# A change to a kernel

A Trainium2 kernel in raw Bass. Each change is traced through the code before it is run; then its result is given, and at the end why.

## The inputs

From the reference program:

~~~python
D_MODEL = 2048
BATCH = 1
SEQ = 256
DEPTH = 1
HEAD_DIM = 128
MIX_WIDTH = D_MODEL
N_HEADS = MIX_WIDTH // HEAD_DIM
N_HEADS_MOBA = N_HEADS // 2
N_HEADS_DIL = N_HEADS - N_HEADS_MOBA
W_MOBA = N_HEADS_MOBA * HEAD_DIM
W_DIL = N_HEADS_DIL * HEAD_DIM
QKV_SPLITS = (W_MOBA, 2 * W_MOBA, 3 * W_MOBA, 3 * W_MOBA + W_DIL, 3 * W_MOBA + 2 * W_DIL)
ROT_DIM = HEAD_DIM // 4
ROPE_THETA = 500000.0
MOBA_BLOCK = 256
MOBA_TOPK = 3
MOBA_QCHUNK = 32
DIL_PAIRS = ((128, 1), (512, 4), (2048, 16))
DIL_BLOCK = 128
D_FF = 4 * D_MODEL
CONV_WIDTH = 3
RMS_EPS = 1e-6
SCALE = HEAD_DIM ** -0.5
NEG = -1e30
kernel_name = 'hymba_moba_dilated_convffn_block'
_drawn_inputs = setup_inputs
def setup_inputs(seed: int = 0) -> dict:
    key = jax.random.key(seed)
    ks = jax.random.split(key, 14)
    f32 = jnp.float32
    def nrm(k, shape, scale):
        return jax.random.normal(k, shape, f32) * scale
    def gain(k, n):
        return 1.0 + 0.02 * jax.random.normal(k, (DEPTH, n), f32)
    return {
        'x': jax.random.normal(ks[0], (BATCH, SEQ, D_MODEL), f32),
        'positions': jnp.broadcast_to(jnp.arange(SEQ, dtype=jnp.int32), (BATCH, SEQ)),
        'attn_pre_g': gain(ks[1], D_MODEL),
        'w_qkv': nrm(ks[2], (DEPTH, D_MODEL, 3 * MIX_WIDTH), D_MODEL ** -0.5),
        'moba_out_g': gain(ks[3], W_MOBA),
        'dil_out_g': gain(ks[4], W_DIL),
        'w_o': nrm(ks[5], (DEPTH, MIX_WIDTH, D_MODEL), MIX_WIDTH ** -0.5),
        'attn_post_g': gain(ks[6], D_MODEL),
        'ffn_pre_g': gain(ks[7], D_MODEL),
        'w_gate': nrm(ks[8], (DEPTH, D_MODEL, D_FF), D_MODEL ** -0.5),
        'w_up': nrm(ks[9], (DEPTH, D_MODEL, D_FF), D_MODEL ** -0.5),
        'conv_w': nrm(ks[10], (DEPTH, CONV_WIDTH, D_FF), CONV_WIDTH ** -0.5),
        'conv_b': nrm(ks[11], (DEPTH, D_FF), 0.01),
        'w_down': nrm(ks[12], (DEPTH, D_FF, D_MODEL), D_FF ** -0.5),
        'ffn_post_g': gain(ks[13], D_MODEL),
    }
def setup_inputs(seed=0):
    import zlib
    import numpy as np
    out = dict(_drawn_inputs(seed))
    spreads = {}
    factors = {'moba_out_g': 17.632,
     'dil_out_g': 16.813,
     'attn_post_g': 3.406,
     'ffn_pre_g': 3.417,
     'conv_b': 24.02,
     'ffn_post_g': 16.659}
    for name, (base, spread) in spreads.items():
        noise = np.random.default_rng([zlib.crc32(name.encode()), seed]).standard_normal(out[name].shape)
        drawn = base * np.exp(spread * noise) if base else spread * noise
        out[name] = __import__('jax').numpy.asarray(drawn.astype(out[name].dtype))
    for name, factor in factors.items():
        out[name] = (out[name] * factor).astype(out[name].dtype)
    return out
~~~

## The kernel

This version passes the check below. Parts that the changes do not touch are left out, as marked.

~~~python
from contextlib import ExitStack
import concourse.bass as bass
from concourse import mybir
ALU = mybir.AluOpType
ACT = mybir.ActivationFunctionType
AX_X = mybir.AxisListType.X
F32 = mybir.dt.float32
F32R = mybir.dt.float32r
I32 = mybir.dt.int32
P = 128
SEQ = 256
D = 2048
DFF = 4 * D
DH = 128
# ... lines 15 to 17 left out
TT = SEQ // P
KT = D // P
FT = DFF // P
CHUNK = 512
# ... lines 22 to 24 left out
UNIT = 1024
RING = 4
CHUNK_UNITS = KT // 2
QUAD_UNITS = 3 * CHUNK_UNITS
OUT_CHUNKS = D // CHUNK
O_START = QUADS * QUAD_UNITS
O_UNITS = OUT_CHUNKS * CHUNK_UNITS
F_START = O_START + O_UNITS
F_ITERS = DFF // CHUNK
F_UNITS = 2 * CHUNK_UNITS
D_START = F_START + F_ITERS * F_UNITS
D_UNITS = 8
D_ITERS = FT // 4
KEYS = 3 * P
SCALE = float(DH) ** -0.5
EPS = 1e-6
ROT = DH // 4
# ... lines 42 to 48 left out
class Chain:
    def __init__(self, eng, sem):
        self.eng, self.sem, self.base, self.n = eng, sem, 0, 0
    def link(self, ins):
        ins.then_inc(self.sem, 1)
        self.n += 1
    def settle(self):
        self.eng.wait_ge(self.sem, self.base + self.n)
# ... lines 57 to 65 left out
def layer_kernel(nc, x, positions, attn_pre_g, w_qkv, moba_dil_g, w_o, attn_post_g, ffn_pre_g,
                 w_gate, w_up, conv, w_down, ffn_post_g, identity, score_mask, key_count,
                 rope_cols, out):
    with ExitStack() as ctx:
        def sb(name, shape, dt=F32):
            return ctx.enter_context(nc.sbuf_tensor(name, shape, dt))
        def sem(name):
            return ctx.enter_context(nc.semaphore(name))
# ... lines 74 to 77 left out
        w_hi = [sb(f"w_hi{s}", [P, UNIT], F32R) for s in range(RING)]
        w_lo = [sb(f"w_lo{s}", [P, UNIT], F32R) for s in range(RING)]
        ident = sb("ident", [P, P])
        ones = sb("ones", [P, P])
        diag = sb("diag", [P, TT, P])
        post_g = sb("post_g", [P, D])
        ffn_g = sb("ffn_g", [P, D])
        cols = sb("cols", [P, 3 * KT])
        conv_c = sb("conv_c", [P, 4, FT])
        rope_c = sb("rope_c", [ROT, 2])
        wait_carrier = sb("wait_carrier", [ROT, 1])
        rope_cos = sb("rope_cos", [ROT, SEQ])
        rope_sin = sb("rope_sin", [ROT, SEQ])
        rms_bc = sb("rms_bc", [P, SEQ])
        group_bc = sb("group_bc", [P, SEQ])
        minus_half = sb("minus_half", [P, TT])
        sumsq = sb("sumsq", [P, TT])
        var = sb("var", [P, TT])
        rms_row = sb("rms_row", [P, TT])
        y_sumsq = sb("y_sumsq", [P, TT, OUT_CHUNKS])
# ... lines 98 to 104 left out
        def place(name, shape, dt=F32, at=None):
            if at is not None:
                plan["at"] = at
            size = 4
            for n in shape[1:]:
                size *= n
            t = nc.alloc_sbuf_tensor_at(name, shape, dt, offset=arena_at + plan["at"])
            plan["at"] += size
            assert plan["at"] <= ARENA, (name, plan["at"])
            return t
# ... lines 115 to 126 left out
        mask_t = place("mask_t", [P, 2, KEYS])
        count_t = place("count_t", [P, 2, KEYS])
# ... lines 129 to 132 left out
        y_gain = place("y_gain", [P, TT, D], at=48 * KIB)
        aT = place("aT", [P, FT, SEQ], at=0)
        gates = [place(f"gate{s}", [P, SEQ]) for s in range(2)]
        conv_acc = [place(f"conv_acc{s}", [P, SEQ]) for s in range(2)]
        act_g = place("act_g", [P, CT, SEQ])
        a_hi = [place(f"a_hi{s}", [P, 2, SEQ], F32R) for s in range(2)]
# ... lines 139 to 153 stand in the diff
        s_stage = [sem(f"stage_full{s}") for s in range(RING)]
        s_hi = sem("w_hi_ready")
        s_lo = sem("w_lo_ready")
        s_used = sem("unit_used")
# ... lines 158 to 162 left out
        s_var = sem("var_ready")
        s_rms = sem("rms_ready")
# ... lines 165 to 169 left out
        s_angle = sem("angles_ready")
        s_sin = sem("sines_ready")
        s_table = sem("rope_tables_ready")
# ... lines 173 to 190 left out
        s_y_sq = sem("y_squared")
        s_y_out = sem("y_evacuated")
        s_gate_out = sem("gate_evacuated")
        s_conv = sem("conv_ready")
        s_gelu = sem("gelu_ready")
        s_gelu_rms = sem("gelu_scaled")
# ... lines 197 to 202 stand in the diff
        s_store = sem("result_stored")
        s_dve = sem("dve_steps")
        s_pool = sem("pool_steps")
# ... lines 206 to 208 left out
        o_last = {c: max(m for m, (cc, _) in enumerate(o_units) if cc == c) for c in range(OUT_CHUNKS)}
# ... lines 210 to 212 left out
        TAIL_END = TAIL_UNITS + RING - 1
# ... lines 214 to 225 left out
        DOWN_DONE = D_START + D_ITERS * D_UNITS
        x_rows = x.rearrange("(t p) d -> p t d", p=P)
        out_rows = out.rearrange("(t p) d -> p t d", p=P)
# ... lines 229 to 235 left out
        def _(sp):
            def load(rnd, s, src, parts):
                wait_from(sp, s_lo, 4 * rnd + s - 3)
                dst = stage[s][:, :].rearrange("p (a n) -> p a n", a=parts)
                sp.dma_start(dst, src).then_inc(s_stage[s], 16)
            for h in range(2):
                for t in range(TT):
                    sp.dma_start(resid[:, t, h * (D // 2):(h + 1) * (D // 2)],
                                 x_rows[:, t, h * (D // 2):(h + 1) * (D // 2)]).then_inc(s_x[h], 16)
            def load_quad(i):
                for part in range(3):
                    col = (i // CHUNKS_PER_GROUP) * (3 * GROUP_W) + part * GROUP_W \
                        + (i % CHUNKS_PER_GROUP) * CHUNK
                    for kp in range(CHUNK_UNITS):
# ... lines 250 to 256 stand in the diff
            for m, (c, kp) in enumerate(o_units):
                load((O_START + m) // RING, m % RING,
                     o_rows[:, 2 * kp:2 * kp + 2, c * CHUNK:(c + 1) * CHUNK], 2)
            with sp.Fori(0, F_ITERS) as i:
                for n in range(F_UNITS):
                    rows = gate_rows if n < CHUNK_UNITS else up_rows
                    kp = n % CHUNK_UNITS
                    load(i * (F_UNITS // RING) + F_START // RING + n // RING, n % RING,
                         rows[:, 2 * kp:2 * kp + 2, bass.ds(i * CHUNK, CHUNK)], 2)
            with sp.Fori(0, D_ITERS) as i:
# ... lines 267 to 275 stand in the diff
        @block.scalar
# ... lines 277 to 291 stand in the diff
                nc.scalar.copy(w_hi[s][:, :], stage[s][:, :]).then_inc(s_hi, 1)
            def residual_high(b, done, gain):
                act.wait_ge(s_xT, done + b + 1)
                for kk in range(2):
                    k = 2 * b + kk
                    nc.scalar.activation(hT_hi[:, k, :], bank[4 + b % 4][:, kk * SEQ:(kk + 1) * SEQ],
                                         ACT.Copy, scale=cols[:, gain + k:gain + k + 1]).then_inc(s_hT_hi, 1)
            def residual_sumsq():
                for t in range(TT):
                    nc.scalar.activation(trash[:, t, :], resid[:, t, :], ACT.Square,
                                         accum_out=sumsq[:, t:t + 1]).then_inc(s_sumsq, 1)
            def attend(i, n, at):
                for h in range(CT):
# ... lines 305 to 310 left out
                    if n == at[h] + 6:
                        act.wait_ge(s_pT, g + 1)
                        nc.scalar.copy(pT[:, :], bank[O_BANK][:, 0:KEYS]).then_inc(s_pT_out, 1)
                    if n == at[h] + 7:
                        act.wait_ge(s_pv, g + 1)
                        nc.scalar.copy(oT[:, bass.ds(g, 1), :],
                                       bank[O_BANK][:, 0:SEQ]).then_inc(s_o_out, 1)
                        nc.scalar.activation(o_sq[:, :], bank[O_BANK][:, 0:SEQ],
                                             ACT.Square).then_inc(s_o_out, 1)
            def v_rows(i):
                act.wait_ge(s_used, v_done(i))
                for t in range(TT):
                    nc.scalar.activation(V[:, t, :], bank[V_BANK + t][:, :], ACT.Copy,
                                         scale=rms_row[:, t:t + 1]).then_inc(s_v_out, 1)
            def mix_high(half):
# ... lines 326 to 344 stand in the diff
                    attend(i, n, ATTEND_AT)
# ... lines 346 to 351 stand in the diff
            def y_squares(c, t, b, signal):
                wait_from(act, signal, c * TT + t)
                nc.scalar.activation(chunk_trash[:, :], bank[b][:, :], ACT.Square,
                                     accum_out=y_sumsq[:, t, c:c + 1]).then_inc(signal, 1)
            for m in range(O_UNITS):
                high_part((O_START + m) // RING, m % RING)
# ... lines 358 to 364 left out
                for c in range(OUT_CHUNKS - 1):
                    if m == min(o_last[c] + 4, O_UNITS - 1):
                        act.wait_ge(s_used, y_done(c))
                        for t in range(TT):
                            y_squares(c, t, 2 * c + t, s_y_sq)
# ... lines 370 to 376 stand in the diff
                y_squares(c, t, 2 * c + t, s_y_sq)
            def ffn_gelu(i, n):
                j = n - 12
                if not 0 <= j < CT:
                    return
                wait_from(act, s_up_out, i * CT)
                act.wait_ge(s_conv, i * CT + j + 1)
                nc.scalar.activation(act_g[:, j, :], conv_acc[j % 2][:, :],
                                     ACT.Gelu_apprx_tanh).then_inc(s_gelu, 1)
# ... lines 386 to 391 stand in the diff
                if n >= RING:
                    high_part((F_START + n) // RING, n % RING)
                ffn_gelu(0, n)
            with act.Fori(1, F_ITERS) as i:
                for n in range(F_UNITS):
                    high_part(i * (F_UNITS // RING) + F_START // RING + n // RING, n % RING)
                    ffn_gelu(i, n)
            def down(i):
                for n in range(D_UNITS):
                    if n % 4 == 0:
                        kk = n // 4
                        wait_from(act, s_used, i * D_UNITS + (D_START + n - 4)
                                  if not (isinstance(i, int) and i == 0) else 0)
                        if isinstance(i, int) and i == 0:
                            act.wait_ge(s_up_out, 4)
                        nc.scalar.copy(a_hi[kk][:, :, :],
                                       aT[:, bass.ds(i * 4 + 2 * kk, 2), :]).then_inc(s_a_hi, 1)
                    high_part(i * (D_UNITS // RING) + D_START // RING + n // RING, n % RING)
            down(0)
# ... lines 411 to 420 stand in the diff
            nc.gpsimd.memset(ones[:, :], 1.0).then_inc(s_ones, 1)
            nc.gpsimd.memset(minus_half[:, :], -0.5).then_inc(s_half, 1)
            pool.wait_ge(s_half, 1)
            def inverse_root(k, dst=rms_row):
                pool.wait_ge(s_var, k + 1)
                nc.gpsimd.tensor_tensor(dst[:, :], var[:, :], minus_half[:, :], ALU.pow).then_inc(s_rms, 1)
            inverse_root(0)
            pool.wait_ge(s_table, 1)
            def rotate(idx, t, h):
# ... lines 430 to 434 left out
                nc.gpsimd.tensor_tensor(t[0:ROT, h, :], t[0:ROT, h, :], sh[:, :], ALU.add).then_inc(s_rope, 1)
# ... lines 436 to 444 left out
            inverse_root(1, group_row)
            rotate_quad(QUADS - 1)
            inverse_root(2, group_row)
            inverse_root(3)
            inverse_root(4)
            def scale_gelu(i, j):
                pool.wait_ge(s_gelu, i * CT + j + 1)
                nc.gpsimd.tensor_tensor(act_g[:, j, :], act_g[:, j, :], rms_bc[:, :],
                                        ALU.mult).then_inc(s_gelu_rms, 1)
            pool.wait_ge(s_bc_copied, 4)
# ... lines 455 to 461 stand in the diff
            def low_part(rnd, s):
                dve.wait_ge(s_hi, 4 * rnd + s + 1)
                wait_from(dve, s_used, 4 * rnd + s - 3)
                nc.vector.tensor_tensor(w_lo[s][:, :], stage[s][:, :], w_hi[s][:, :].bitcast(F32),
                                        ALU.subtract).then_inc(s_lo, 1)
            def residual_low(b, done, gain):
                dve.wait_ge(s_hT_hi, done + 2 * b + 2)
                for kk in range(2):
                    k = 2 * b + kk
                    nc.vector.scalar_tensor_tensor(
                        out=hT_lo[:, k, :], in0=bank[4 + b % 4][:, kk * SEQ:(kk + 1) * SEQ],
                        scalar=cols[:, gain + k:gain + k + 1], in1=hT_hi[:, k, :].bitcast(F32),
                        op0=ALU.mult, op1=ALU.subtract).then_inc(s_hT_lo, 1)
            def mean_square(width):
                nc.vector.tensor_scalar(var[:, :], sumsq[:, :], 1.0 / width, EPS,
                                        ALU.mult, ALU.add).then_inc(s_var, 1)
            def diagonals(k, factor=rms_row):
                dve.wait_ge(s_rms, k + 1)
                for t in range(TT):
                    nc.vector.tensor_scalar(diag[:, t, :], ident[:, :], factor[:, t:t + 1], None,
                                            ALU.mult).then_inc(s_diag, 1)
            def keep_broadcast(k, dst, b):
                dve.wait_ge(s_bc, k + 1)
                nc.vector.tensor_copy(dst[:, :], bank[b][:, 0:SEQ]).then_inc(s_bc_copied, 1)
# ... lines 486 to 493 left out
            chain.link(nc.vector.tensor_scalar(turns[:, :], turns[:, :], ROUND_MAGIC, None, ALU.subtract))
            chain.settle()
            for part in TWO_PI_PARTS:
                chain.link(nc.vector.scalar_tensor_tensor(out=angle[:, :], in0=turns[:, :], scalar=-part,
                                                          in1=angle[:, :], op0=ALU.mult, op1=ALU.add))
                chain.settle()
            chain.link(nc.vector.tensor_scalar(angle[:, :], angle[:, :], PI, -PI, ALU.min, ALU.max))
            chain.settle()
            chain.link(nc.vector.scalar_tensor_tensor(out=cos_arg[:, :], in0=angle[:, :], scalar=-1.0,
                                                      in1=angle[:, :], op0=ALU.mult, op1=ALU.max))
# ... lines 504 to 513 stand in the diff
                    if n == at[h] + 4:
                        dve.wait_ge(s_score, g + 1)
                        chain.link(nc.vector.tensor_tensor(masked[:, :], bank[S_BANK][:, 0:KEYS],
                                                           mask_t[:, group, :], ALU.add))
                        chain.settle()
                        for t, (a, b) in enumerate(((0, P), (P, KEYS))):
                            chain.link(nc.vector.tensor_reduce(row_max[:, t:t + 1], masked[:, a:b], AX_X,
                                                               ALU.max))
                        chain.settle()
                        nc.vector.tensor_scalar(neg_max[:, :], row_max[:, :], -SCALE, None,
                                                ALU.mult).then_inc(s_max, 1)
                    if n == at[h] + 5:
# ... lines 526 to 534 left out
                        for t, (a, b) in enumerate(((0, P), (P, KEYS))):
                            nc.vector.tensor_scalar(probs[:, a:b], probs[:, a:b], rden[:, t:t + 1], None,
                                                    ALU.mult).then_inc(s_prob, 1)
            def take_head(i, part, h):
                t, b, done, left = ((qT, Q_BANK, q_done, s_q_out), (kT, K_BANK, k_done, s_k_out))[part]
                dve.wait_ge(s_used, done(i))
                wait_from(dve, s_score, i * CT + (h - CT + 1)
                          if not (isinstance(i, int) and i == 0) else 0)
                nc.vector.tensor_tensor(t[:, h, :], bank[b + h // 2][:, (h % 2) * SEQ:(h % 2 + 1) * SEQ],
                                        rms_bc[:, :], ALU.mult).then_inc(left, 1)
# ... lines 545 to 560 left out
            def mix_heads(half):
                for k in range(half * CT, (half + 1) * CT):
                    nc.vector.scalar_tensor_tensor(out=oT[:, k, :], in0=oT[:, k, :],
                                                   scalar=cols[:, 2 * KT + k:2 * KT + k + 1],
                                                   in1=group_bc[:, :], op0=ALU.mult,
                                                   op1=ALU.mult).then_inc(s_mix, 1)
            def mix_low(half):
                dve.wait_ge(s_mix_hi, half + 1)
                sl = slice(half * CT, (half + 1) * CT)
                nc.vector.tensor_tensor(mixT_lo[:, sl, :], oT[:, sl, :], mixT_hi[:, sl, :].bitcast(F32),
                                        ALU.subtract).then_inc(s_mix_lo, 1)
            def quad(i):
                first = isinstance(i, int) and i == 0
                last = isinstance(i, int) and i == QUADS - 1
                for n in range(QUAD_UNITS):
# ... lines 576 to 581 stand in the diff
                    if first and n == 10:
                        diagonals(0)
                    if first and n == 11:
                        keep_broadcast(0, rms_bc, S_BANK)
# ... lines 586 to 596 left out
                    if not first:
                        attend(i, n, ATTEND_AT, 1 if last else 0)
                    for h in range(CT):
                        if n == Q_AT[h]:
                            take_head(i, 0, h)
# ... lines 602 to 607 stand in the diff
            chain.leave(QUADS - 2)
            quad(QUADS - 1)
            def take_y(c, t, k):
                dve.wait_ge(s_y_sq, k + 1)
                nc.vector.tensor_tensor(y_gain[:, t, c * CHUNK:(c + 1) * CHUNK], bank[2 * c + t][:, :],
                                        post_g[:, c * CHUNK:(c + 1) * CHUNK], ALU.mult).then_inc(s_y_out, 1)
            dve.wait_ge(s_gain, 32)
            for m in range(O_UNITS):
                low_part((O_START + m) // RING, m % RING)
# ... lines 617 to 623 left out
                    mix_heads(3)
                    mix_low(2)
                    mix_low(3)
                for c in range(OUT_CHUNKS - 1):
# ... lines 628 to 643 stand in the diff
                    nc.vector.scalar_tensor_tensor(out=resid[:, t, cs], in0=y_gain[:, t, cs],
                                                   scalar=rms_row[:, t:t + 1], in1=resid[:, t, cs],
                                                   op0=ALU.mult, op1=ALU.add).then_inc(s_resid, 1)
            def take_gate(i, n):
# ... lines 648 to 654 left out
                dve.wait_ge(s_used, gate_done(i))
# ... lines 656 to 659 left out
                nc.vector.tensor_tensor(gate[:, :], bank[GATE_BANK + j // 2][:, (j % 2) * SEQ:(j % 2 + 1) * SEQ],
                                        rms_bc[:, :], ALU.mult).then_inc(s_gate_out, 1)
# ... lines 662 to 666 left out
                chain.settle()
                nc.vector.scalar_tensor_tensor(out=acc[:, 2:SEQ], in0=gate[:, 0:SEQ - 2], scalar=col(0),
                                               in1=acc[:, 2:SEQ], op0=ALU.mult, op1=ALU.add).then_inc(s_conv, 1)
            def take_up(i, n):
                j = n - 3
                if not 0 <= j < CT:
                    return
                dve.wait_ge(s_used, up_done(i))
                dve.wait_ge(s_gelu_rms, i * CT + j + 1)
                nc.vector.tensor_tensor(aT[:, bass.ds(i * CT + j, 1), :],
# ... lines 677 to 687 stand in the diff
                    dve.wait_ge(s_sumsq, 2 * TT)
                    mean_square(D)
                if n == 10:
# ... lines 691 to 695 left out
            with dve.Fori(1, F_ITERS) as i:
# ... lines 697 to 702 left out
            def down(i):
                for n in range(D_UNITS):
                    if n % 4 == 0:
                        kk = n // 4
                        dve.wait_ge(s_a_hi, i * 2 + kk + 1)
                        nc.vector.tensor_tensor(a_lo[kk][:, :, :], aT[:, bass.ds(i * 4 + 2 * kk, 2), :],
                                                a_hi[kk][:, :, :].bitcast(F32), ALU.subtract).then_inc(s_a_lo, 1)
                    low_part(i * (D_UNITS // RING) + D_START // RING + n // RING, n % RING)
                    if isinstance(i, int) and i == 0 and n == RING - 1:
                        for j in range(CT):
                            take_up(F_ITERS - 1, 3 + j)
# ... lines 714 to 736 stand in the diff
                if b >= 4:
                    pe.wait_ge(s_hT_lo, b_done + 2 * (b - 4) + 2)
                for kk in range(2):
                    for t in range(TT):
                        k = 2 * b + kk
                        ins = nc.tensor.transpose(bank[4 + b % 4][:, kk * SEQ + t * P:kk * SEQ + (t + 1) * P],
                                                  resid[:, t, k * P:(k + 1) * P], ident[:, :])
                ins.then_inc(s_xT, 1)
            def broadcast(k, b):
                pe.wait_ge(s_diag, (k + 1) * TT)
                for t in range(TT):
                    ins = nc.tensor.matmul(bank[b][:, t * P:(t + 1) * P], ones[:, :], diag[:, t, :],
                                           start=True, stop=True)
                ins.then_inc(s_bc, 1)
            def column_unit(rnd, s, kp, first_bank):
                pe.wait_ge(s_lo, 4 * rnd + s + 1)
                for kk in range(2):
                    k = 2 * kp + kk
                    for j in range(CT):
# ... lines 756 to 761 left out
                        ins = nc.tensor.matmul(o, w_lo[s][:, w], hT_hi[:, k, :], start=False,
                                               stop=(k == KT - 1), skip_group_check=True)
                ins.then_inc(s_used, 1)
            def row_unit(rnd, s, kp, banks, hi, lo, last):
                pe.wait_ge(s_lo, 4 * rnd + s + 1)
                for kk in range(2):
                    k = 2 * kp + kk
                    w = slice(kk * CHUNK, (kk + 1) * CHUNK)
                    for t in range(TT):
                        ts = slice(t * P, (t + 1) * P)
                        o = bank[banks + t][:, :]
                        nc.tensor.matmul(o, lo[:, k, ts], w_hi[s][:, w], start=(k == 0), stop=False,
                                         skip_group_check=True)
                        nc.tensor.matmul(o, hi[:, k, ts], w_lo[s][:, w], start=False, stop=False,
                                         skip_group_check=True)
                        ins = nc.tensor.matmul(o, hi[:, k, ts], w_hi[s][:, w], start=False, stop=last and kk == 1,
                                               skip_group_check=True)
                ins.then_inc(s_used, 1)
            def attend(i, n, at):
                for h in range(CT):
                    g = i * CT + (h - CT)
                    hs = slice(h * DH, (h + 1) * DH)
# ... lines 784 to 791 left out
                    if n == at[h] + 4:
                        pe.wait_ge(s_o_out, 2 * g + 2)
                        for t in range(TT):
                            ins = nc.tensor.matmul(bank[O_BANK][:, bass.ds(g * 2 + (SSQ_COL + t), 1)],
                                                   o_sq[:, t * P:(t + 1) * P], ones[:, 0:1],
                                                   start=True, stop=True)
                        ins.then_inc(s_ssq, 1)
                for h in range(CT):
                    g = i * CT + (h - CT)
                    if n == at[h]:
                        pe.wait_ge(s_rope, i * (2 * CT) + (h - CT + 1))
                        o = bank[S_BANK]
# ... lines 804 to 806 left out
                    if n == at[h] + 2:
                        pe.wait_ge(s_prob, 2 * g + 2)
                        for j in range(3):
# ... lines 810 to 816 stand in the diff
                last = isinstance(i, int) and i == QUADS - 1
                for n in range(QUAD_UNITS):
                    rnd, s, kp = i * (QUAD_UNITS // RING) + n // RING, n % RING, n % CHUNK_UNITS
                    if first and n < KT // 2:
                        pe.wait_ge(s_hT_lo, 2 * n + 2)
                    if not first and n == 0:
                        pe.wait_ge(s_q_out, i * CT)
                    if not first and n == CHUNK_UNITS:
                        pe.wait_ge(s_k_out, i * CT)
                    if n == 2 * CHUNK_UNITS:
                        if first:
                            pe.wait_ge(s_hT_lo, KT)
                        else:
                            pe.wait_ge(s_v_out, i * TT)
                    if n < 2 * CHUNK_UNITS:
# ... lines 832 to 839 stand in the diff
                        broadcast(1, O_BANK)
                    if last and n == 2:
# ... lines 842 to 851 stand in the diff
                quad(i)
            quad(QUADS - 1)
            pe.wait_ge(s_mix_lo, 2)
            pe.wait_ge(s_q_out, QUADS * CT)
            for m, (c, kp) in enumerate(o_units):
# ... lines 857 to 866 left out
                row_unit((O_START + m) // RING, m % RING, kp, 2 * c, mixT_hi, mixT_lo, m == o_last[c])
                if m < TAIL_UNITS:
                    attend(QUADS, m, ATTEND_TAIL)
# ... lines 870 to 877 stand in the diff
                for n in range(F_UNITS):
                    if first and n < KT // 2:
                        pe.wait_ge(s_hT_lo, KT + 2 * n + 2)
                    if not first and n == 0:
                        pe.wait_ge(s_gate_out, i * CT)
                    if not first and n == CHUNK_UNITS:
# ... lines 884 to 919 stand in the diff
def _shape_constants():
    import numpy as np
    q, k = np.arange(SEQ)[:, None], np.arange(SEQ)[None, :]
    d = q - k
# ... lines 924 to 928 left out
    half = ROT // 2
    freq = (np.float32(500000.0) ** (-np.arange(half, dtype=np.float32) / np.float32(half))).astype(np.float32)
    rope = np.stack([np.tile(freq, 2), np.repeat(np.float32([-1, 1]), half)], axis=1).astype(np.float32)
    return np.eye(P, dtype=np.float32), mask, count.astype(np.float32), rope
def kernel(x, positions, attn_pre_g, w_qkv, moba_out_g, dil_out_g, w_o, attn_post_g,
# ... lines 934 to 937 left out
    identity, mask, count, rope = _shape_constants()
    conv = np.concatenate([np.asarray(conv_w)[0], np.asarray(conv_b)], axis=0)
# ... lines 940 to 965 left out
~~~

## The check

Each version is built for the chip and then run in the instruction-level simulator with its race detector on. The run must end, and the outputs must be finite and agree with the reference within bounds. A version can fail by a data race, a semaphore race, a deadlock, NaN or inf, wrong values, a read of memory that it has not written, or a refusal by the build. The simulator fills memory that was never written with NaN and refuses most reads of bytes that still belong to an earlier tile.

## Change 1, to the kernel above

~~~diff
--- before.py
+++ after.py
@@ -139,15 +139,18 @@
         a_lo = [place(f"a_lo{s}", [P, 2, SEQ], F32R) for s in range(2)]
         trash = place("trash", [P, TT, D], at=0)
         y_out = place("y_out", [P, TT, D], at=0)
+        square_out = place("square_out", [P, 4, UNIT])
         angle = place("angle", [ROT, SEQ], at=48 * KIB)
         turns = place("turns", [ROT, SEQ])
         cos_arg = place("cos_arg", [ROT, SEQ])
         pos_i = place("pos_i", [ROT, SEQ], I32)
-        bank = [ctx.enter_context(nc.psum_tensor(f"bank{b}", [P, CHUNK], F32)) for b in range(8)]
+        psum = ctx.enter_context(nc.psum_tensor("psum", [P, 8 * CHUNK], F32))
+        bank = [psum[:, b * CHUNK:(b + 1) * CHUNK] for b in range(8)]
         Q_BANK, K_BANK, V_BANK, S_BANK, O_BANK = 0, 2, 4, 6, 7
         GATE_BANK, UP_BANK = 0, 2
         SSQ_COL = KEYS
         s_x = [sem(f"x_loaded{h}") for h in range(2)]
+        s_boot = sem("boot_consts_loaded")
         s_const = sem("consts_loaded")
         s_rope_in = sem("rope_inputs_loaded")
         s_gain = sem("gain_rows_loaded")
@@ -197,6 +200,7 @@
         s_up_out = sem("up_evacuated")
         s_a_hi = sem("a_hi_ready")
         s_a_lo = sem("a_lo_ready")
+        s_first_rows = sem("first_token_tile_done")
         s_d_sq = sem("down_squared")
         s_d_out = sem("down_evacuated")
         s_res = sem("result_ready")
@@ -250,7 +254,16 @@
                         n = part * CHUNK_UNITS + kp
                         load(i * (QUAD_UNITS // RING) + n // RING, n % RING,
                              qkv_rows[:, 2 * kp:2 * kp + 2, bass.ds(col, CHUNK)], 2)
+            def load_constants():
+                sp.dma_start(cols[:, KT:2 * KT], ffn_pre_g).then_inc(s_const, 16)
+                sp.dma_start(cols[:, 2 * KT:3 * KT], moba_dil_g).then_inc(s_const, 16)
+                sp.dma_start(conv_c[:, :, :], conv).then_inc(s_const, 16)
+                sp.dma_start(mask_t[:, :, :], score_mask.rearrange("g p k -> p g k")).then_inc(s_const, 16)
+                sp.dma_start(count_t[:, :, :], key_count.rearrange("g p k -> p g k")).then_inc(s_const, 16)
+                sp.dma_start(post_g[:, :], attn_post_g.to_broadcast((P, D))).then_inc(s_gain, 16)
+                sp.dma_start(ffn_g[:, :], ffn_post_g.to_broadcast((P, D))).then_inc(s_gain, 16)
             load_quad(0)
+            load_constants()
             with sp.Fori(1, QUADS - 1) as i:
                 load_quad(i)
             load_quad(QUADS - 1)
@@ -267,9 +280,9 @@
                 for n in range(D_UNITS):
                     load(i * (D_UNITS // RING) + D_START // RING + n // RING, n % RING,
                          down_rows[:, bass.ds(i * 4 + n // 2, 1), (n % 2) * UNIT:(n % 2 + 1) * UNIT], 1)
-            for c in range(OUT_CHUNKS):
-                for t in range(TT):
-                    sp.wait_ge(s_res, c * TT + t + 1)
+            for t in range(TT):
+                for c in (0, 2):
+                    sp.wait_ge(s_res, t * OUT_CHUNKS + c + 1)
                     sp.dma_start(out_rows[:, t, c * CHUNK:(c + 1) * CHUNK],
                                  y_out[:, t, c * CHUNK:(c + 1) * CHUNK]).then_inc(s_store, 16)
             sp.wait_ge(s_store, 16 * OUT_CHUNKS * TT)
@@ -277,15 +290,8 @@
         def _(act):
             act.dma_start(pos_i[:, :], positions.to_broadcast((ROT, SEQ))).then_inc(s_rope_in, 16)
             act.dma_start(rope_c[:, :], rope_cols).then_inc(s_rope_in, 16)
-            act.dma_start(ident[:, :], identity).then_inc(s_const, 16)
-            act.dma_start(cols[:, 0:KT], attn_pre_g).then_inc(s_const, 16)
-            act.dma_start(cols[:, KT:2 * KT], ffn_pre_g).then_inc(s_const, 16)
-            act.dma_start(cols[:, 2 * KT:3 * KT], moba_dil_g).then_inc(s_const, 16)
-            act.dma_start(conv_c[:, :, :], conv).then_inc(s_const, 16)
-            act.dma_start(mask_t[:, :, :], score_mask.rearrange("g p k -> p g k")).then_inc(s_const, 16)
-            act.dma_start(count_t[:, :, :], key_count.rearrange("g p k -> p g k")).then_inc(s_const, 16)
-            act.dma_start(post_g[:, :], attn_post_g.to_broadcast((P, D))).then_inc(s_gain, 16)
-            act.dma_start(ffn_g[:, :], ffn_post_g.to_broadcast((P, D))).then_inc(s_gain, 16)
+            act.dma_start(ident[:, :], identity).then_inc(s_boot, 16)
+            act.dma_start(cols[:, 0:KT], attn_pre_g).then_inc(s_boot, 16)
             def high_part(rnd, s):
                 act.wait_ge(s_stage[s], 16 * (rnd + 1))
                 wait_from(act, s_used, 4 * rnd + s - 3)
@@ -326,19 +332,22 @@
                 act.wait_ge(s_mix, (half + 1) * CT)
                 nc.scalar.copy(mixT_hi[:, half * CT:(half + 1) * CT, :],
                                oT[:, half * CT:(half + 1) * CT, :]).then_inc(s_mix_hi, 1)
-            act.wait_ge(s_const, 16 * 7)
-            act.wait_ge(s_angle, 1)
-            nc.scalar.activation(rope_sin[:, :], angle[:, :], ACT.Sin).then_inc(s_sin, 1)
-            nc.scalar.activation(rope_cos[:, :], cos_arg[:, :], ACT.Sin).then_inc(s_sin, 1)
+            act.wait_ge(s_boot, 16 * 2)
             def quad(i):
                 for n in range(QUAD_UNITS):
                     if isinstance(i, int) and i == 0:
                         if n < KT // 2:
                             residual_high(n, 0, 0)
                         if n == 8:
+                            for h in range(2):
+                                act.wait_ge(s_x[h], 16 * TT)
                             residual_sumsq()
                     high_part(i * (QUAD_UNITS // RING) + n // RING, n % RING)
                     if isinstance(i, int) and i == 0:
+                        if n == 3:
+                            act.wait_ge(s_angle, 1)
+                            nc.scalar.activation(rope_sin[:, :], angle[:, :], ACT.Sin).then_inc(s_sin, 1)
+                            nc.scalar.activation(rope_cos[:, :], cos_arg[:, :], ACT.Sin).then_inc(s_sin, 1)
                         continue
                     if n == 3:
                         v_rows(i - 1)
@@ -346,6 +355,7 @@
                     if isinstance(i, int) and n in (10, 14):
                         mix_high((n - 10) // 4)
             quad(0)
+            act.wait_ge(s_const, 16 * 5)
             with act.Fori(1, QUADS - 1) as i:
                 quad(i)
             quad(QUADS - 1)
@@ -370,7 +380,7 @@
             def high_parts_ahead(n0, n1):
                 for n in range(n0, n1):
                     high_part((F_START + n) // RING, n % RING)
-            high_parts_ahead(0, RING)
+            high_parts_ahead(0, RING - 1)
             c = OUT_CHUNKS - 1
             act.wait_ge(s_used, y_done(c))
             for t in range(TT):
@@ -386,6 +396,8 @@
             for n in range(F_UNITS):
                 if n < KT // 2:
                     residual_high(n, KT // 2, KT)
+                if n == 1:
+                    high_parts_ahead(RING - 1, RING)
                 if n == 8:
                     act.wait_ge(s_resid, OUT_CHUNKS * TT)
                     residual_sumsq()
@@ -411,10 +423,24 @@
             act.wait_ge(s_up_out, FT)
             with act.Fori(1, D_ITERS) as i:
                 down(i)
+            def down_squares(t, half):
+                b = (t * OUT_CHUNKS + 2 * half) * CHUNK
+                nc.scalar.activation(square_out[:, 2 * t + half, :], psum[:, b:b + UNIT], ACT.Square,
+                                     accum_out=y_sumsq[:, t, half:half + 1]).then_inc(s_d_sq, 1)
+            act.wait_ge(s_first_rows, 1)
+            act.wait_ge(s_up_out, FT)
+            down_squares(0, 0)
+            act.wait_ge(s_d_out, 1)
+            down_squares(0, 1)
             act.wait_ge(s_used, DOWN_DONE)
-            for c in range(OUT_CHUNKS):
-                for t in range(TT):
-                    y_squares(c, t, (4 if c < 2 else 0) + 2 * (c % 2) + t, s_d_sq)
+            down_squares(1, 0)
+            act.wait_ge(s_d_out, 3)
+            down_squares(1, 1)
+            for t in range(TT):
+                for c in (1, 3):
+                    act.wait_ge(s_res, t * OUT_CHUNKS + c + 1)
+                    act.dma_start(out_rows[:, t, c * CHUNK:(c + 1) * CHUNK],
+                                  y_out[:, t, c * CHUNK:(c + 1) * CHUNK]).then_inc(s_store, 16)
         @block.gpsimd
         def _(pool):
             chain = Chain(pool, s_pool)
@@ -455,7 +481,10 @@
             with pool.Fori(0, F_ITERS) as i:
                 for j in range(CT):
                     scale_gelu(i, j)
-            inverse_root(5)
+            for t in range(TT):
+                pool.wait_ge(s_var, 6 + t)
+                nc.gpsimd.tensor_tensor(rms_row[:, t:t + 1], var[:, t:t + 1], minus_half[:, t:t + 1],
+                                        ALU.pow).then_inc(s_rms, 1)
         @block.vector
         def _(dve):
             chain = Chain(dve, s_dve)
@@ -504,10 +533,11 @@
             chain.settle()
             nc.vector.tensor_scalar(cos_arg[:, :], cos_arg[:, :], -1.0, 1.5707963267948966,
                                     ALU.mult, ALU.add).then_inc(s_angle, 1)
-            dve.wait_ge(s_sin, 2)
-            nc.vector.tensor_scalar(rope_sin[:, :], rope_sin[:, :], rope_c[:, 1:2], None,
-                                    ALU.mult).then_inc(s_table, 1)
-            dve.wait_ge(s_const, 16 * 7)
+            dve.wait_ge(s_boot, 16 * 2)
+            def sign_sines():
+                dve.wait_ge(s_sin, 2)
+                nc.vector.tensor_scalar(rope_sin[:, :], rope_sin[:, :], rope_c[:, 1:2], None,
+                                        ALU.mult).then_inc(s_table, 1)
             def attend(i, n, at, group):
                 for h in range(CT):
                     g = i * CT + (h - CT)
@@ -576,6 +606,8 @@
                     if first and n < KT // 2:
                         residual_low(n, 0, 0)
                     low_part(i * (QUAD_UNITS // RING) + n // RING, n % RING)
+                    if first and n == 5:
+                        sign_sines()
                     if first and n == 9:
                         dve.wait_ge(s_sumsq, TT)
                         mean_square(D)
@@ -602,6 +634,7 @@
                         if n == K_AT[h]:
                             take_head(i, 1, h)
             quad(0)
+            dve.wait_ge(s_const, 16 * 5)
             with dve.Fori(1, QUADS - 1) as i:
                 chain.enter(i, 1, 6 * CT)
                 quad(i)
@@ -628,16 +661,16 @@
                     if m == min(o_last[c] + 4, O_UNITS - 1):
                         for t in range(TT):
                             take_y(c, t, c * TT + t)
-            for n in range(RING):
+            for n in range(RING - 1):
                 low_part((F_START + n) // RING, n % RING)
             c = OUT_CHUNKS - 1
-            for t in range(TT):
-                take_y(c, t, c * TT + t)
+            dve.wait_ge(s_y_sq, OUT_CHUNKS * TT)
             chain.link(nc.vector.tensor_reduce(sumsq[:, :], y_sumsq[:, :, :], AX_X, ALU.add))
             chain.settle()
             mean_square(D)
+            take_y(c, 0, c * TT)
             dve.wait_ge(s_rms, 4)
-            dve.wait_ge(s_y_out, OUT_CHUNKS * TT)
+            dve.wait_ge(s_y_out, (OUT_CHUNKS - 1) * TT)
             def add_y(c):
                 cs = slice(c * CHUNK, (c + 1) * CHUNK)
                 for t in range(TT):
@@ -677,11 +710,18 @@
                                         bank[UP_BANK + j // 2][:, (j % 2) * SEQ:(j % 2 + 1) * SEQ],
                                         act_g[:, j, :], ALU.mult).then_inc(s_up_out, 1)
             add_y(0)
+            take_y(c, 1, c * TT + 1)
             for n in range(F_UNITS):
                 if n < KT // 2:
-                    if n % 2 == 0 and n // 2 + 1 < OUT_CHUNKS:
+                    if n in (2, 4):
+                        if n == 4:
+                            dve.wait_ge(s_y_out, OUT_CHUNKS * TT)
                         add_y(n // 2 + 1)
                     residual_low(n, KT, KT)
+                    if n == 0:
+                        add_y(1)
+                if n == 1:
+                    low_part((F_START + RING - 1) // RING, (RING - 1) % RING)
                 if n >= RING:
                     low_part((F_START + n) // RING, n % RING)
                 if n == 9:
@@ -714,23 +754,31 @@
             down(0)
             with dve.Fori(1, D_ITERS) as i:
                 down(i)
-            for c in range(OUT_CHUNKS):
-                cs = slice(c * CHUNK, (c + 1) * CHUNK)
-                for t in range(TT):
-                    dve.wait_ge(s_d_sq, c * TT + t + 1)
-                    nc.vector.tensor_tensor(y_out[:, t, cs], bank[(4 if c < 2 else 0) + 2 * (c % 2) + t][:, :],
-                                            ffn_g[:, cs], ALU.mult).then_inc(s_d_out, 1)
-            chain.link(nc.vector.tensor_reduce(sumsq[:, :], y_sumsq[:, :, :], AX_X, ALU.add))
-            chain.settle()
-            mean_square(D)
-            dve.wait_ge(s_rms, 6)
-            dve.wait_ge(s_d_out, OUT_CHUNKS * TT)
-            for c in range(OUT_CHUNKS):
-                cs = slice(c * CHUNK, (c + 1) * CHUNK)
-                for t in range(TT):
+            def take_down(t, half):
+                b = (t * OUT_CHUNKS + 2 * half) * CHUNK
+                hs = slice(half * UNIT, (half + 1) * UNIT)
+                nc.vector.tensor_tensor(y_out[:, t, hs], psum[:, b:b + UNIT], ffn_g[:, hs],
+                                        ALU.mult).then_inc(s_d_out, 1)
+            def finish_rows(t):
+                take_down(t, 1)
+                dve.wait_ge(s_d_sq, 2 * t + 1)
+                take_down(t, 0)
+                dve.wait_ge(s_d_sq, 2 * t + 2)
+                chain.link(nc.vector.tensor_reduce(sumsq[:, t:t + 1], y_sumsq[:, t, 0:2], AX_X, ALU.add))
+                chain.settle()
+                nc.vector.tensor_scalar(var[:, t:t + 1], sumsq[:, t:t + 1], 1.0 / D, EPS,
+                                        ALU.mult, ALU.add).then_inc(s_var, 1)
+                dve.wait_ge(s_rms, 6 + t)
+                dve.wait_ge(s_d_out, 2 * t + 2)
+                for c in range(OUT_CHUNKS):
+                    cs = slice(c * CHUNK, (c + 1) * CHUNK)
                     nc.vector.scalar_tensor_tensor(out=y_out[:, t, cs], in0=y_out[:, t, cs],
                                                    scalar=rms_row[:, t:t + 1], in1=resid[:, t, cs],
                                                    op0=ALU.mult, op1=ALU.add).then_inc(s_res, 1)
+            dve.wait_ge(s_first_rows, 1)
+            finish_rows(0)
+            dve.wait_ge(s_used, DOWN_DONE)
+            finish_rows(1)
         @block.tensor
         def _(pe):
             def transpose_residual(b, b_done):
@@ -810,7 +858,7 @@
                             ins = nc.tensor.transpose(bank[O_BANK][:, j * P:(j + 1) * P],
                                                       probs[:, j * P:(j + 1) * P], ident[:, :])
                         ins.then_inc(s_pT, 1)
-            pe.wait_ge(s_const, 16 * 7)
+            pe.wait_ge(s_boot, 16 * 2)
             pe.wait_ge(s_ones, 1)
             def quad(i):
                 first = isinstance(i, int) and i == 0
@@ -832,8 +880,10 @@
                         column_unit(rnd, s, kp, (Q_BANK, K_BANK)[n // CHUNK_UNITS])
                     else:
                         row_unit(rnd, s, kp, V_BANK, hT_hi, hT_lo, kp == CHUNK_UNITS - 1)
-                    if first and n < 4:
-                        transpose_residual(n + 4, 0)
+                    if first and n < 6:
+                        if n == 2:
+                            pe.wait_ge(s_x[1], 16 * TT)
+                        transpose_residual(n + 2, 0)
                     if first and n == 9:
                         broadcast(0, S_BANK)
                     if last and n == 0:
@@ -842,10 +892,8 @@
                         pe.wait_ge(s_bc_copied, 2)
                     if not first:
                         attend(i, n, ATTEND_AT)
-            for b in range(4):
-                if b == 0:
-                    for h in range(2):
-                        pe.wait_ge(s_x[h], 16 * TT)
+            pe.wait_ge(s_x[0], 16 * TT)
+            for b in range(2):
                 transpose_residual(b, 0)
             quad(0)
             with pe.Fori(1, QUADS - 1) as i:
@@ -870,8 +918,8 @@
             def transpose_updated(b):
                 pe.wait_ge(s_resid, (b // 2 + 1) * TT)
                 transpose_residual(b, KT)
-            pe.wait_ge(s_y_out, OUT_CHUNKS * TT)
-            for b in range(4):
+            pe.wait_ge(s_y_out, (OUT_CHUNKS - 1) * TT)
+            for b in range(2):
                 transpose_updated(b)
             def ffn(i):
                 first = isinstance(i, int) and i == 0
@@ -884,36 +932,57 @@
                         pe.wait_ge(s_up_out, i * CT)
                     column_unit(i * (F_UNITS // RING) + F_START // RING + n // RING, n % RING,
                                 n % CHUNK_UNITS, (GATE_BANK, UP_BANK)[n // CHUNK_UNITS])
-                    if first and n < 4:
-                        transpose_updated(n + 4)
+                    if first and n < 6:
+                        if n == 0:
+                            pe.wait_ge(s_y_out, OUT_CHUNKS * TT)
+                        transpose_updated(n + 2)
                     if first and n == 9:
                         broadcast(3, S_BANK)
             ffn(0)
             with pe.Fori(1, F_ITERS) as i:
                 ffn(i)
+            def down_rows_of(n, t, first):
+                kk, half, s, k = n // 4, n % 2, n % RING, (n // 2) % 2
+                ts = slice(t * P, (t + 1) * P)
+                for a, w in ((a_lo, w_hi), (a_hi, w_lo), (a_hi, w_hi)):
+                    for c in range(2):
+                        ins = nc.tensor.matmul(
+                            bank[t * OUT_CHUNKS + 2 * half + c], a[kk][:, k, ts],
+                            w[s][:, c * CHUNK:(c + 1) * CHUNK],
+                            start=(first and n < 2 and a is a_lo), stop=False, skip_group_check=True)
+                return ins
             def down(i):
                 first = isinstance(i, int) and i == 0
                 for n in range(D_UNITS):
-                    kk, half = n // 4, n % 2
-                    s = n % RING
+                    kk = n // 4
                     if n % 4 == 0:
                         pe.wait_ge(s_a_lo, i * 2 + kk + 1)
                     if first and n == 1:
                         pe.wait_ge(s_up_out, FT)
                     pe.wait_ge(s_lo, i * D_UNITS + (D_START + n + 1))
-                    k = (n // 2) % 2
                     for t in range(TT):
-                        ts = slice(t * P, (t + 1) * P)
-                        for a, w in ((a_lo, w_hi), (a_hi, w_lo), (a_hi, w_hi)):
-                            for c in range(2):
-                                ins = nc.tensor.matmul(
-                                    bank[(4 if half == 0 else 0) + 2 * c + t][:, :], a[kk][:, k, ts],
-                                    w[s][:, c * CHUNK:(c + 1) * CHUNK],
-                                    start=(first and n < 2 and a is a_lo), stop=False, skip_group_check=True)
+                        ins = down_rows_of(n, t, first)
                     ins.then_inc(s_used, 1)
             down(0)
-            with pe.Fori(1, D_ITERS) as i:
+            with pe.Fori(1, D_ITERS - 1) as i:
                 down(i)
+            i = D_ITERS - 1
+            for n in range(RING):
+                pe.wait_ge(s_a_lo, i * 2 + 1)
+                pe.wait_ge(s_lo, i * D_UNITS + (D_START + n + 1))
+                for t in range(TT):
+                    ins = down_rows_of(n, t, False)
+                ins.then_inc(s_used, 1)
+            for t in range(TT):
+                for n in range(RING, D_UNITS):
+                    if t == 0:
+                        pe.wait_ge(s_a_lo, i * 2 + 2)
+                        pe.wait_ge(s_lo, i * D_UNITS + (D_START + n + 1))
+                    ins = down_rows_of(n, t, False)
+                    if t == 1:
+                        ins.then_inc(s_used, 1)
+                if t == 0:
+                    ins.then_inc(s_first_rows, 1)
 def _columns(v):
     import numpy as np
     return np.ascontiguousarray(np.asarray(v).reshape(-1, P).T)
~~~

### Trace

1. Hunks in order.
- Arena: adds `square_out` [P,4,UNIT] after `y_out`. Eight PSUM tensors become one `psum` with `bank[b]` slices.
- Semaphores `s_boot` and `s_first_rows` are new.
- SP: `load_constants()` follows `load_quad(0)`, with `s_const` now 5 DMAs and `s_gain` 2. Stores go row tile by row tile, SP taking c=0,2.
- ACT: waits `s_boot`; sines move to n==3 of quad 0; x waits before `residual_sumsq`; `s_const` 80 after quad 0; three high parts ahead, the fourth at n==1; `down_squares`; stores c=1,3.
- Pool: last inverse root split per t.
- DVE: `sign_sines` at n==5; `take_y`/`add_y` reordered; `take_down`/`finish_rows`.
- PE: transposes two ahead instead of four; down banks become `t*4+2*half+c`; last down iteration split by t.

2. Arena bytes. `y_out` at 0 takes 2*2048*4 = 16 KiB, so `square_out` holds 16..32 KiB; `angle` then resets to 48 KiB. `aT` spans 0..64 KiB, so `square_out` covers `aT` k=16..31 and `y_out` k=0..15. Can a square overwrite `aT` before it is read? ACT writes only after `s_first_rows`; PE signals that after `s_a_lo >= 32`, so DVE has finished every `aT` read, and ACT's copies precede those. Closed.

3. PSUM. 8*512*4 = 16 KiB, exactly the partition, replacing eight 2 KiB tensors. `psum[:, b:b+UNIT]` spans two whole banks in ACT and DVE reads; the Trainium skill's advanced details state that one instruction may read multiple PSUM banks. Matmul outputs stay 512 wide at bank starts. The `bass.ds(g*2+(SSQ_COL+t),1)` column now has a static base added; it still lands in bank 7.

4. Boot constants. Who reads what before `s_const`? Quad 0 uses `ident` (PE transposes, DVE `diagonals`) and `cols[:, 0:KT]` (ACT, DVE); all three wait `s_boot` 32. Mask, count, conv and the other gains are first used in `attend` for i>=1 or later, after the DVE and ACT waits for 80. `s_gain` 32 still precedes `take_y`. Does SP stall for ever? `load_quad(0)` ends with unit 23 needing `s_lo >= 20`, which quad 0 supplies without `s_const`. Closed.

5. x halves. b=0,1 read k=0..3, inside half 0. b=2,3 at n=0,1 are also k<8. b=4 at n==2 waits `s_x[1]` 32. ACT sums squares after waiting both halves. DVE at n needs b=n, which PE transposes at n-2, after unit n-2 whose low part DVE did at n-2. b=4 reuses bank 4 after `s_hT_lo >= 2`, already waited. No cycle.

6. Sines. ACT n==3 waits `s_angle`, which DVE signals before quad 0. DVE n==5 waits `s_sin` 2. ACT gets to n==3 needing b=3, done by PE at n=1. Pool rotates after `s_table`. What could overwrite `angle`/`cos_arg` at 48..52 KiB earlier? `trash` stops at 16 KiB and comes at n==8 on the same engine. The hidden placements are not shown, but quad outputs begin after n=8, after DVE's n==5 wait. Closed.

7. The y tail. DVE waits `s_y_sq` 8, reduces, settles, writes `var`, then takes bank 6 (t=0). `s_y_out >= 6` covers c=0..2, and `add_y(0..2)` touch only those. `add_y(3)` at n==4 waits 8. PE's b=0,1 use banks 4,5 (c=2), evacuated at 6; b=2,3 use banks 6,7 after 8. The first gate unit writes banks 0,1, free at 6.

8. FFN start deadlock check. PE: b=0,1 need `s_resid` 2 (`add_y(0)`). Unit 0 needs `residual_low(0)`; b=2 then needs `s_resid` 4, from `add_y(1)` right after that low part. DVE n=1 needs b=1, ready, then low part of unit 3, whose high part ACT issues at n==1 after `residual_high(1)`. DVE n=2: `add_y(2)`, then needs b=2. PE n=2 uses unit 2, then b=4 with `s_resid` 6. DVE n=4: `add_y(3)`, needs b=4; PE n=4, b=6 needs 8. Unit 3's low part precedes PE n=3. Every edge points backward.

9. Down's first trip. Unit n=0 now writes banks 0,1 (t=0) and 4,5 (t=1), where it formerly wrote 4..7; the `s_up_out` wait is still at n==1. Are banks 0,1 drained? They are gate banks. The last `take_gate` reads feed the conv whose final instruction signals `s_conv`. ACT at n=12..15 of the last FFN iteration waits those before it reaches `down(0)`, then copies `a_hi`; DVE's `a_lo` follows, and PE waits `s_a_lo >= 1`. The conv reads the gate result; lines 662-666, with that wait, are not shown. The chain through `s_conv`, ACT and `s_a_lo` orders the reads before PE. Banks 4,5 were read by the low parts. Banks 2,3 at n==1 wait `s_up_out` FT. Closed.

10. Start flags: n=0 starts banks 0,1,4,5 and n=1 starts 2,3,6,7, each once on its first `a_lo` matmul; each bank is one group, so no flag clears a neighbour.

11. Last down iteration. `Fori(1,15)` then i=15: units n=0..3 increment `s_used`; n=4..7 at t=0 wait `s_a_lo` 32 and `s_lo`, and do not increment `s_used`; the t=1 pass increments four times, so `DOWN_DONE` is reached. Does the delayed `s_used` block producers? Slots 0..3 for n=4..7 need units n=0..3 only, and no later unit exists. Closed.

12. Finish. t=0: DVE reads banks 2,3 (half 1) while ACT reads 0,1 and PE writes 4..7. `s_d_out >= 1` lets ACT read 2,3; `s_d_sq >= 1` lets DVE read 0,1. t=1: both wait `DOWN_DONE`; ACT reads 4,5, DVE 6,7; the swap waits are `s_d_out` 3 and `s_d_sq` 3. ACT's preceding `down_squares(0,1)` is unaffected. No bank is shared at once.

13. Counts. `s_var` stands at 5 after `inverse_root(4)`; t=0 makes 6, t=1 makes 7, matching `6+t` on Pool and on DVE through `s_rms`. `y_sumsq[:, t, 0:2]` holds both halves, at `s_d_sq` 2t+2. `var` columns are disjoint, and DVE's own `s_d_out` wait orders its `y_out` reads.

14. Stores. `s_res` rises in t-major order 1..8; SP waits 1,3,5,7 and ACT 2,4,6,8. Eight DMAs give 128, the value SP waits for; only the total is waited on, so mixed queues do not confuse it.

15. Weighing: no failing place appears. The riskiest new access is unit 0 of down writing banks 0,1, closed by `pe.wait_ge(s_a_lo, i * 2 + kk + 1)` behind the conv chain. A small residue remains in the merged PSUM tensor's dynamic column and in the unprinted lines. The forecast is a pass.

Verdict before the run: it passes the check (chance of passing: 84 in 100).

### Result

The version passed the check. It also gave the right result on a Trainium2 chip.

## Why change 1 passed

A near version read memory that it had not written, or went out of bounds:

~~~text
RuntimeError: Attempt to read data for sbuf tensor y_out_76 (id: 73) accessed memory that's potentially conflicting with
  - trash_75 (line 111, 
~~~

From that version to this one:

~~~diff
--- before.py
+++ after.py
@@ -140,4 +140,5 @@
         trash = place("trash", [P, TT, D], at=0)
         y_out = place("y_out", [P, TT, D], at=0)
+        square_out = place("square_out", [P, 4, UNIT])
         angle = place("angle", [ROT, SEQ], at=48 * KIB)
         turns = place("turns", [ROT, SEQ])
@@ -425,5 +426,5 @@
             def down_squares(t, half):
                 b = (t * OUT_CHUNKS + 2 * half) * CHUNK
-                nc.scalar.activation(trash[:, t, half * UNIT:(half + 1) * UNIT], psum[:, b:b + UNIT], ACT.Square,
+                nc.scalar.activation(square_out[:, 2 * t + half, :], psum[:, b:b + UNIT], ACT.Square,
                                      accum_out=y_sumsq[:, t, half:half + 1]).then_inc(s_d_sq, 1)
             act.wait_ge(s_first_rows, 1)
~~~

The easiest place to break is the scratch output of `down_squares`, which ACT writes while `y_out` is live. DVE runs `take_down(t, 1)` first, and ACT squares that half only after `s_d_out`. The scratch must therefore not share bytes with `y_out`.

The near version wrote `trash[:, t, half * UNIT:(half + 1) * UNIT]`. Both `trash` and `y_out` are placed `at=0` with shape [P, TT, D], so each slice is the same bytes as the matching `y_out` half. For half 1 the squares land after DVE's product and replace it. For half 0 DVE writes last, after `s_d_sq`. The message says the read of `y_out_76` conflicts with `trash_75`. The reader is likely the final `scalar_tensor_tensor` at c=2; the message does not name the instruction.

`square_out = place("square_out", [P, 4, UNIT])` follows `y_out`, so it takes 16 to 32 KiB and is disjoint from 0 to 16 KiB. It covers `aT` k=16..31, whose reads end before `s_first_rows`, since PE waits `s_a_lo` 32 first. The deciding rule, that two live tensors may not share bytes, comes from the code's placements and the message. The passing version also gave the right result on the chip; no chip run of the near version is shown.

The trace in hindsight. The forecast was right. Step 2 decided it: 16 KiB for `y_out` and 16..32 KiB for `square_out`, recounted the same. It tested the overlap with `aT` only; the clash that failed nearby, squares over a live `y_out`, follows from its numbers but was not asked. Step 15 named banks 0,1 as the riskiest access instead. One sentence of step 3 is false as written: not every matmul output is 512 wide at a bank start, since `broadcast` writes 128-column slices at `t * P` and the sums of squares write single columns; each still stays inside one bank, so the step's conclusion holds. Step 6 rests partly on left-out placements and head timings, and step 9 partly on the left-out conv lines, though ACT's printed `s_conv` wait and DVE's own `a_lo` stand in the chain. The pass settles in the simulator the doubt about the dynamic column of `psum`, and bears out the two-bank reads and the split last down iteration; the chip run gave right values too.

To carry over. When a change reorders a square-and-scale tail so that one engine's discarded output is written after another engine's kept output, compare the placed byte ranges of the two tensors, not only their names and semaphores.
